# A change to a kernel

A Trainium2 kernel in Tile for eight cores. Each change is traced through the code before it is run; then its result is given, and at the end why.

## The inputs

From the reference program:

~~~python
D_MODEL = 2048
BATCH = 1
SEQ = 256
DEPTH = 1
DEC_BATCH = 1
DEC_SEQ = 256
PAST_LEN = 128
D_MIX = D_MODEL
W_RG = D_MIX // 2
RG_BLOCKS = 4
RG_BS = W_RG // RG_BLOCKS
RG_C = 8.0
CONV_W = 4
CONV_LEFT = 2
GLA_HEADS = 4
GLA_DV = (D_MIX - W_RG) // GLA_HEADS
GLA_DK = GLA_DV // 2
GK_RANK = 16
GATE_NORM = 16.0
CHUNK = 64
D_FF = 4 * D_MODEL
EPS = 1e-6
QK_W = GLA_HEADS * GLA_DK
V_W = GLA_HEADS * GLA_DV
P_IN = 2 * W_RG + 2 * QK_W + 2 * V_W + 2 * GK_RANK
kernel_name = 'hymba_style_rglru_gla_encoder'
_drawn_inputs = setup_float32
def setup_float32(seed: int = 0) -> dict:
    key = jax.random.key(0)
    ks = jax.random.split(key, 32)
    f32 = jnp.float32
    def nrm(k, shape, scale):
        return scale * jax.random.normal(k, shape, f32)
    def gain(k, n):
        return 1.0 + 0.05 * jax.random.normal(k, (DEPTH, n), f32)
    def lam(k):
        u = jax.random.uniform(k, (DEPTH, W_RG), f32, 0.9, 0.999)
        sg = u ** (1.0 / RG_C)
        return jnp.log(sg) - jnp.log1p(-sg)
    return {
        'x_prompt': jax.random.normal(ks[0], (BATCH, SEQ, D_MODEL), f32),
        'x_sample': jax.random.normal(ks[1], (DEC_BATCH, DEC_SEQ, D_MODEL), f32),
        'norm_mix_pre': gain(ks[2], D_MODEL),
        'w_in': nrm(ks[3], (DEPTH, D_MODEL, P_IN), D_MODEL ** -0.5),
        'rg_conv_w': nrm(ks[4], (DEPTH, CONV_W, W_RG), CONV_W ** -0.5),
        'rg_conv_b': nrm(ks[5], (DEPTH, W_RG), 0.02),
        'rg_a_w_fwd': nrm(ks[6], (DEPTH, RG_BLOCKS, RG_BS, RG_BS), RG_BS ** -0.5),
        'rg_a_b_fwd': nrm(ks[7], (DEPTH, W_RG), 0.02),
        'rg_i_w_fwd': nrm(ks[8], (DEPTH, RG_BLOCKS, RG_BS, RG_BS), RG_BS ** -0.5),
        'rg_i_b_fwd': nrm(ks[9], (DEPTH, W_RG), 0.02),
        'rg_lambda_fwd': lam(ks[10]),
        'rg_a_w_bwd': nrm(ks[11], (DEPTH, RG_BLOCKS, RG_BS, RG_BS), RG_BS ** -0.5),
        'rg_a_b_bwd': nrm(ks[12], (DEPTH, W_RG), 0.02),
        'rg_i_w_bwd': nrm(ks[13], (DEPTH, RG_BLOCKS, RG_BS, RG_BS), RG_BS ** -0.5),
        'rg_i_b_bwd': nrm(ks[14], (DEPTH, W_RG), 0.02),
        'rg_lambda_bwd': lam(ks[15]),
        'gla_gk_w_fwd': nrm(ks[16], (DEPTH, GK_RANK, QK_W), GK_RANK ** -0.5),
        'gla_gk_b_fwd': nrm(ks[17], (DEPTH, QK_W), 0.1),
        'gla_gk_w_bwd': nrm(ks[18], (DEPTH, GK_RANK, QK_W), GK_RANK ** -0.5),
        'gla_gk_b_bwd': nrm(ks[19], (DEPTH, QK_W), 0.1),
        'gla_norm': gain(ks[20], GLA_DV),
        'w_out': nrm(ks[21], (DEPTH, D_MIX, D_MODEL), D_MIX ** -0.5),
        'norm_mix_post': gain(ks[22], D_MODEL),
        'norm_ffn_pre': gain(ks[23], D_MODEL),
        'w_up': nrm(ks[24], (DEPTH, D_MODEL, D_FF), D_MODEL ** -0.5),
        'w_down': nrm(ks[25], (DEPTH, D_FF, D_MODEL), D_FF ** -0.5),
        'norm_ffn_post': gain(ks[26], D_MODEL),
    }
def setup_float32(seed=0):
    import zlib
    import numpy as np
    out = dict(_drawn_inputs(seed))
    spreads = {}
    factors = {'rg_a_b_fwd': 40.523,
     'rg_i_b_fwd': 23.885,
     'rg_a_b_bwd': 42.371,
     'rg_i_b_bwd': 21.993,
     'gla_gk_b_fwd': 3.536,
     'gla_gk_b_bwd': 3.623}
    for name, (base, spread) in spreads.items():
        noise = np.random.default_rng([zlib.crc32(name.encode()), seed]).standard_normal(out[name].shape)
        drawn = base * np.exp(spread * noise) if base else spread * noise
        out[name] = __import__('jax').numpy.asarray(drawn.astype(out[name].dtype))
    for name, factor in factors.items():
        out[name] = (out[name] * factor).astype(out[name].dtype)
    return out
def setup_inputs():
    return {k: jnp.asarray(v).astype(jnp.bfloat16) for k, v in setup_float32(0).items()}
~~~

## The kernel

This version passes the check below. Parts that the changes do not touch are left out, as marked.

~~~python
import ml_dtypes
import numpy as np
import concourse.bass as bass
from concourse import mybir
F32 = mybir.dt.float32
BF = mybir.dt.bfloat16
ACT = mybir.ActivationFunctionType
OP = mybir.AluOpType
G8 = [list(range(8))]
D = 2048
EPS = 1e-6
NB = ("core_a", "core_b")
ALL = ("core_a", "core_b", "hbm")
def input_shard_spec():
    s = {
        "rg_conv_w": (None, None, NB),
        "rg_conv_b": (None, NB),
        "gla_gk_w_fwd": (None, None, NB),
        "gla_gk_w_bwd": (None, None, NB),
        "gla_gk_b_fwd": (None, NB),
        "gla_gk_b_bwd": (None, NB),
        "w_up": (None, None, ALL),
        "w_down": (None, ALL, None),
    }
    for d in ("fwd", "bwd"):
        s["rg_a_w_" + d] = (None, NB, None, None)
        s["rg_i_w_" + d] = (None, NB, None, None)
        s["rg_a_b_" + d] = (None, NB)
        s["rg_i_b_" + d] = (None, NB)
        s["rg_lambda_" + d] = (None, NB)
# ... lines 31 to 41 stand in the diff
    for j in range(128):
        for i in range(128):
            if j // 64 == i // 64:
# ... lines 45 to 59 stand in the diff
    pid = nc.partition_id()
    n256 = (pid // 2) * 256
    n128 = (pid // 2) * 128
    s_id = pid & 1
    xs = [ins["x_prompt"], ins["x_sample"]]
    cm_d = nc.inline_tensor(_consts(), name="c_cm")
    ET = mybir.EngineType
    with tc.sbuf_pool(name="sb", bufs=1) as pool, tc.sbuf_pool(name="wk", bufs=2) as wk, \
            tc.psum_pool(name="pm", bufs=5) as pm, tc.psum_pool(name="pt", bufs=2) as pt, \
            tc.psum_pool(name="ps", bufs=1) as ps, \
            tc.manual_schedule(engines={ET.PE, ET.Activation, ET.DVE, ET.Pool, ET.SP}):
        def sb(shape, dt, name, tag=None):
            return pool.tile(shape, dt, name=name, tag=tag or name)
        def mm_tile():
            return pm.tile([128, 512], F32, name="mm")
        prm_r = [sb([12, 128], BF, "prm_r%d" % i) for i in range(2)]
        r0 = 0
        prm_ops = []
        def prow_load(ap, n):
            nonlocal r0
            prm_ops.append((r0, n, ap))
            r0 += n
            return r0 - n
        def rows(nm):
            return ins[nm][0].rearrange("(m c) -> m c", c=128)
        i_cw = prow_load(ins["rg_conv_w"][0].rearrange("j (m c) -> (j m) c", c=128), 8)
        i_cb = prow_load(rows("rg_conv_b"), 2)
        i_gkb, i_ab, i_lam = [], [], []
        for d in ("fwd", "bwd"):
            i_gkb.append(prow_load(rows("gla_gk_b_" + d), 1))
        for d in ("fwd", "bwd"):
            i_ab.append(prow_load(rows("rg_a_b_" + d), 2))
            prow_load(rows("rg_i_b_" + d), 2)
        for d in ("fwd", "bwd"):
            i_lam.append(prow_load(rows("rg_lambda_" + d), 2))
# ... lines 95 to 103 stand in the diff
        P.dma_start(out=prow[:], in_=ins["norm_mix_pre"][0].rearrange("(r c) -> r c", c=128))
        P.dma_start(out=gkw[0:16, 0, :], in_=ins["gla_gk_w_fwd"][0])
        P.dma_start(out=gkw[16:32, 1, :], in_=ins["gla_gk_w_bwd"][0])
        for i, (a, n, ap) in enumerate(prm_ops):
            (S if i < 3 else P).dma_start(out=prm_r[a // 12][a % 12:a % 12 + n, :], in_=ap)
        rgw = [sb([128, 2, 256], BF, "rgw%d" % i) for i in range(4)]
        def load_rgw(i):
            nm = "rg_%s_w_%s" % (("a", "i")[i % 2], ("fwd", "bwd")[i // 2])
            Q.dma_start(out=rgw[i][:], in_=ins[nm][0, 0].rearrange("(k p) c -> p k c", p=128))
        x_sb = sb([128, 2, D], BF, "x_sb")
        w_in = ins["w_in"][0].rearrange("(k p) c -> p k c", p=128)
        def load_x(s):
            for a in range(2):
                Q.dma_start(out=x_sb[:, a, :], in_=xs[s][0, a * 128:(a + 1) * 128, :], cond=(s_id == s))
        def win(off, n, name, eng=Q):
            t = sb([128, 16, n], BF, name)
            eng.dma_start(out=t[:], in_=w_in[:, :, off])
            return t
        load_x(0)
        load_x(1)
        w_lr = win(bass.ds(5120, 32), 32, "w_lr", S)
        w_rx = win(bass.ds(n256, 256), 256, "w_rx", S)
# ... lines 126 to 134 stand in the diff
            load_rgw(i)
        w_gt = win(bass.ds(n256 + 1024, 256), 256, "w_gt")
        Q.dma_start(out=w_qk[:, 1], in_=w_in[:, :, bass.ds(n128 + 2560, 128)])
# ... lines 138 to 144 stand in the diff
                        in_=xs[s][0, bass.ds(pid * 32, 32), :].rearrange("(h t) (j f) -> (t j) h f", h=2, j=4))
        w_o = sb([128, 4, D], BF, "w_o")
        wod = ins["w_out"][0]
        for h in range(2):
            Q.dma_start(out=w_o[:, 2 * h:2 * h + 2, :],
                        in_=wod[bass.ds(n256 + 1024 * h, 256), :].rearrange("(k p) c -> p k c", p=128))
        w_u = sb([128, 16, 1024], BF, "w_u")
        wud = ins["w_up"][0].rearrange("(k p) c -> p k c", p=128)
        def load_wu(eng, c):
            eng.dma_start(out=w_u[:, :, c * 256:(c + 1) * 256], in_=wud[:, :, c * 256:(c + 1) * 256])
        for c in range(2):
            load_wu(Q, c)
        epsb = sb([128, 1], F32, "epsb")
        V.memset(epsb[:], EPS)
        oneb = sb([128, 1], F32, "oneb")
        V.memset(oneb[:], 16.0 + 2.0 ** -19)
        dum = sb([128, 1], F32, "dum")
        S.activation(dum[:], epsb[:], ACT.Abs_reciprocal_sqrt)
        onesf = sb([128, 128], F32, "onesf")
        V.memset(onesf[:], 1.0)
        onesb = sb([128, 128], BF, "onesb")
        V.memset(onesb[:], 1.0)
        ones1 = sb([128, 256], F32, "ones1")
        V.memset(ones1[:], 1.0)
        PC = sb([128, 2, 257], F32, "PC")
        V.memset(PC[:, :, 0:1], 0.0)
        xp = sb([128, 2, 259], BF, "xp")
        V.memset(xp[:, :, 0:2], 0.0)
        V.memset(xp[:, :, 258:259], 0.0)
        identf = sb([128, 128], F32, "identf")
        V.tensor_copy(identf[:], ident)
        wpT = sb([128, 16], F32, "wpT")
        t0 = ps.tile([128, 16], BF, name="small")
        T.transpose(t0[:], prow[:], ident[0:16, 0:16])
        V.tensor_copy(wpT[:], t0[:])
        xT = sb([128, 16, 256], BF, "xT")
        ss = sb([128, 2], F32, "ss")
        tps = [pm.tile([128, 4, 2, 128], BF, name="mm") for _ in range(4)]
        for a in range(2):
            for g in range(4):
                for k in range(4):
                    kk = g * 4 + k
                    T.transpose(tps[g][:, k, a, :], x_sb[:, a, kk * 128:(kk + 1) * 128], ident)
                V.tensor_tensor(xT[:, g * 4:g * 4 + 4, a * 128:(a + 1) * 128], tps[g][:, :, a, :],
                                wpT[:, g * 4:g * 4 + 4].unsqueeze(2).to_broadcast([128, 4, 128]), OP.mult)
            junk = wk.tile([128, D], BF, name="part")
            S.activation(junk[:], x_sb[:, a, :], ACT.Square, accum_out=ss[:, a:a + 1])
        rt = sb([128, 2], F32, "rt")
        S.activation(rt[:], ss[:], ACT.Abs_reciprocal_sqrt, bias=epsb[:], scale=1.0 / D)
        S.activation(dum[:], epsb[:], ACT.Exp)
        def proj(w, m0, m, ps_out):
            for k in range(16):
                T.matmul(ps_out, w[:, k, m0:m0 + m], xT[:, k, :], start=(k == 0), stop=(k == 15))
        def half(m):
            return slice(m * 256, (m + 1) * 256)
        pl = pt.tile([32, 256], F32, name="tp")
        proj(w_lr, 0, 32, pl[:])
        prm = sb([128, 24], F32, "prm")
        def prm_load(i):
            t1 = ps.tile([128, 12], BF, name="small")
            T.transpose(t1[:], prm_r[i][:], ident[0:12, 0:12])
            V.tensor_copy(prm[:, i * 12:i * 12 + 12], t1[:])
        prm_load(0)
        cdg = sb([128, 8, 128], BF, "cdg")
        for i in range(8):
            V.tensor_scalar(cdg[:, i, :], ident, prm[:, i_cw + i:i_cw + i + 1], None, OP.mult)
        px = mm_tile()
        proj(w_rx, 0, 128, px[:, half(0)])
        dg = sb([128, 2, 128], F32, "dg")
        rbp = ps.tile([128, 256], F32, name="small")
        for a in range(2):
            V.tensor_scalar(dg[:, a, :], identf[:], rt[:, a:a + 1], None, OP.mult)
            T.matmul(rbp[:, a * 128:(a + 1) * 128], onesf[:], dg[:, a, :], start=True, stop=True)
        rb = sb([128, 256], F32, "rb")
        V.tensor_copy(rb[:], rbp[:])
        lrT = sb([32, 256], BF, "lrT")
        V.tensor_tensor(lrT[:], pl[:], rb[0:32, :], OP.mult)
        proj(w_rx, 128, 128, px[:, half(1)])
        V.tensor_tensor(xp[:, :, 2:258], px[:].rearrange("p (m t) -> p m t", m=2),
                        rb[:].unsqueeze(1).to_broadcast([128, 2, 256]), OP.mult)
# ... lines 225 to 227 left out
        pg = mm_tile()
        for d in range(2):
            T.matmul(pg[:, half(d)], gkw[:, d, :], lrT[:], start=True, stop=True)
        yb = sb([128, 516], F32, "yb")
        ya = sb([128, 516], F32, "ya")
        for d in range(2):
            V.tensor_scalar(yb[:, half(d)], pg[:, half(d)], prm[:, i_gkb[d]:i_gkb[d] + 1], None, OP.add)
        V.tensor_copy(yb[:, 512:516], prm[:, i_lam[0]:i_lam[0] + 4])
        S.activation(ya[:], yb[:], ACT.Abs)
        S.activation(ya[:], ya[:], ACT.Exp, scale=-1.0)
        S.activation(ya[:], ya[:], ACT.Ln, bias=1.0)
        S.activation(dum[:], epsb[:], ACT.Exp)
        pq = mm_tile()
        proj(w_q, 0, 128, pq[:, 0:256])
        pc = mm_tile()
        xc = sb([128, 2, 256], BF, "xc")
        for m in range(2):
            for j in range(4):
                T.matmul(pc[:, half(m)], cdg[:, j * 2 + m, :], xp[:, m, j:j + 256], start=(j == 0), stop=(j == 3))
        qk = sb([128, 2, 256], F32, "qk")
        V.scalar_tensor_tensor(qk[:, 0, :], pq[:, 0:256], 128 ** -0.5, rb[:], OP.mult, OP.mult)
        for m in range(2):
            V.tensor_scalar(xc[:, m, :], pc[:, half(m)], prm[:, i_cb + m:i_cb + m + 1], None, OP.add)
        V.scalar_tensor_tensor(yb[:], yb[:], 0.0, ya[:], OP.min, OP.subtract)
        hc = sb([128, 4], F32, "hc")
        V.tensor_scalar(hc[:], yb[:, 512:516], 4.0, None, OP.mult)
        for d in range(2):
            V.tensor_tensor_scan(PC[:, d, 1:257], ones1[:], yb[:, half(d)], 0.0, OP.mult, OP.add)
        Rr = sb([128, 2, 2, 128], F32, "Rr")
        refs = PC[:, :, 64:193:128].unsqueeze(3).to_broadcast([128, 2, 2, 128])
        P.tensor_tensor(Rr[:, 0], PC[:, 0, 1:257].rearrange("p (b t) -> p b t", b=2), refs[:, 0], OP.subtract)
        P.tensor_tensor(Rr[:, 1], refs[:, 1], PC[:, 1, 0:256].rearrange("p (b t) -> p b t", b=2), OP.subtract)
        cx = sb([128, 2, 2], F32, "cx")
        V.tensor_tensor(cx[:], PC[:, :, 128:193:64], PC[:, :, 64:129:64], OP.subtract)
        gz = sb([128, 2, 256], BF, "gz")
        gw = sb([128, 2, 256], BF, "gw")
        pgt0 = mm_tile()
        proj(w_gt, 0, 128, pgt0[:, 0:256])
        V.scalar_tensor_tensor(gz[:, 0, :], pgt0[:, 0:256], -1.0, rb[:], OP.mult, OP.mult)
        rg_all = sb([128, 12, 256], F32, "rg_all")
        a_t, rs_t, ix_t = rg_all[:, 0:4], rg_all[:, 4:8], rg_all[:, 8:12]
        ths = []
        th_all = sb([128, 4, 2, 256], F32, "th_all", tag="hall0")
        for c in range(4):
            d, m = c // 2, c % 2
            pr = mm_tile()
            th = th_all[:, c]
            for g in range(2):
                for k in range(2):
                    T.matmul(pr[:, half(g)], rgw[d * 2 + g][:, k, m * 128:(m + 1) * 128], xc[:, k, :],
                             start=(k == 0), stop=(k == 1))
            for g in range(2):
                S.activation(th[:, g, :], pr[:, half(g)], ACT.Tanh, scale=0.5,
                             bias=hb_[:, d * 4 + g * 2 + m:d * 4 + g * 2 + m + 1])
            ths.append(th)
            V.scalar_tensor_tensor(ix_t[:, c], th[:, 1, :], 1.0, xc[:, m, :], OP.add, OP.mult)
        for c in range(4):
            S.activation(a_t[:, c], ths[c][:, 0, :], ACT.Exp, scale=hc[:, c:c + 1], bias=hc[:, c:c + 1])
            P.tensor_tensor(rs_t[:, c], a_t[:, c], a_t[:, c], OP.mult)
        pgt1 = mm_tile()
        proj(w_gt, 128, 128, pgt1[:, 0:256])
        V.scalar_tensor_tensor(gz[:, 1, :], pgt1[:, 0:256], -1.0, rb[:], OP.mult, OP.mult)
        V.tensor_tensor(gw[:], gz[:], gz[:], OP.mult)
        V.tensor_scalar(gw[:], gw[:], 0.044715, 1.0, OP.mult, OP.add)
        V.tensor_tensor(gw[:], gw[:], gz[:], OP.mult)
        EF_t = sb([128, 2, 2, 256], F32, "EF", tag="hall0")
        EF = [EF_t[:, i] for i in range(2)]
        FF = [sb([128, 2, 256], BF, "FF%d" % i) for i in range(2)]
        FX = [[sb([128, 128], BF, "FX%d%d" % (i, d)) for d in range(2)] for i in range(2)]
        for i in range(2):
            S.activation(EF[i], Rr[:].rearrange("p d b t -> p d (b t)"), ACT.Exp, scale=(1.0 - 2 * i) / 16)
        S.activation(cx[:], cx[:], ACT.Exp, scale=1.0 / 16)
        def factors(i, eng):
            eng.tensor_tensor(FF[i][:], qk[:, i, :].unsqueeze(1).to_broadcast([128, 2, 256]), EF[i], OP.mult)
            for d in range(2):
                blk = 1 - d if i == 0 else d
                eng.tensor_scalar(FX[i][d][:], FF[i][:, d, blk * 128:blk * 128 + 128], cx[:, d, blk:blk + 1], None, OP.mult)
        factors(0, P)
        S.activation(gw[:], gw[:], ACT.Tanh, scale=-0.7978845608028654)
        sz = sb([128, 2, 256], BF, "sz")
        st = sb([128, 2, 256], BF, "st")
        psgs = []
        for m in range(2):
            psg = mm_tile()
            proj(w_g, m * 128, 128, psg[:, 0:256])
            psgs.append(psg)
        V.tensor_tensor(sz[:, 0, :], psgs[0][:, 0:256], rb[:], OP.mult)
        S.activation(st[:, 0, :], sz[:, 0, :], ACT.Tanh, scale=0.5)
        for c in range(4):
            V.scalar_tensor_tensor(ix_t[:, c], rs_t[:, c], 1.0, ix_t[:, c], OP.subtract, OP.mult)
        V.scalar_tensor_tensor(gw[:], gw[:], 1.0, gz[:], OP.add, OP.mult)
        V.tensor_tensor(sz[:, 1, :], psgs[1][:, 0:256], rb[:], OP.mult)
        S.activation(st[:, 1, :], sz[:, 1, :], ACT.Tanh, scale=0.5)
        S.activation(dum[:], epsb[:], ACT.Abs_reciprocal_sqrt)
# ... lines 322 to 328 stand in the diff
        V.tensor_copy(prm2[:], t2_[:])
        wfT = prm2[:, 0:16]
        gnh = sb([128, 2], F32, "gnh")
        V.tensor_scalar(gnh[:], prm2[:, 16:18], 0.5, None, OP.mult)
        pk = mm_tile()
        proj(w_k, 0, 128, pk[:, 0:256])
        V.scalar_tensor_tensor(st[:], st[:], 1.0, sz[:], OP.add, OP.mult)
        V.tensor_tensor(qk[:, 1, :], pk[:, 0:256], rb[:], OP.mult)
        factors(1, V)
        A = [sb([128, 256], BF, "A%d" % j) for j in range(2)]
        mm = lambda o, l, r: T.matmul(o, l, r, start=True, stop=True)
        def scores(blk):
            qF, kF, qB, kB = [FF[i][:, d, blk * 128:(blk + 1) * 128] for d, i in ((0, 0), (0, 1), (1, 0), (1, 1))]
            pa = pt.tile([128, 192], F32, name="tp")
            mm(pa[:, 64:128], kF, qF[:, 64:128])
            mm(pa[0:64, 0:64], kF[:, 0:64], qF[:, 0:64])
            mm(pa[64:128, 0:64], kB[:, 64:128], qB[:, 0:64])
            mm(pa[0:64, 128:192], kB[:, 0:64], qB[:, 0:64])
            mm(pa[64:128, 128:192], kB[:, 64:128], qB[:, 64:128])
            t2 = wk.tile([128, 64], BF, name="t2")
            dst = A[blk][:, blk * 128:(blk + 1) * 128]
            V.tensor_tensor(dst, pa[:, 0:128], maskX, OP.mult)
            V.tensor_tensor(t2[:], pa[:, 128:192], maskY, OP.mult)
            for h in range(2):
                dq = A[blk][h * 64:h * 64 + 64, blk * 128 + h * 64:blk * 128 + h * 64 + 64]
                V.tensor_tensor(dq, dq, t2[h * 64:h * 64 + 64, :], OP.add)
        vt = sb([128, 2, 256], BF, "vt")
        def vproj(a):
            pv = mm_tile()
            for k in range(16):
                T.matmul(pv[:, 0:256], xT[:, k, a * 128:(a + 1) * 128], w_v[:, k, :], start=(k == 0), stop=(k == 15))
            S.activation(vt[:, a, :], pv[:, 0:256], ACT.Copy, scale=rt[:, a:a + 1])
        us = {}
        def rg_u(d, m):
            c = d * 2 + m
            us[d, m] = wk.tile([128, 256], F32, name="u_", bufs=4)
            P.tensor_tensor(us[d, m][:], ix_t[:, c], rs_t[:, c], OP.mult)
        def rg_scan(m):
            for d in range(2):
                u, a_ = us[d, m], a_t[:, d * 2 + m]
                if d == 0:
                    V.tensor_tensor_scan(u[:], a_, u[:], 0.0, OP.mult, OP.add)
                else:
                    V.tensor_tensor_scan(u[:, ::-1], a_[:, ::-1], u[:, ::-1], 0.0, OP.mult, OP.add)
            hm = wk.tile([128, 256], F32, name="hsum")
            V.tensor_tensor(hm[:], us[0, m][:], us[1, m][:], OP.add)
            return hm
        mixT = sb([128, 4, 2, 8, 16], BF, "mixT")
        def tok(ap):
            return ap.rearrange("p (s h t) -> p s h t", s=8, h=2)
        def mix(i):
            return mixT[:, i, :, :, :].rearrange("p h s t -> p s h t")
        for m in range(2):
# ... lines 382 to 393 stand in the diff
        for d in range(2):
            j, i = (0, 1) if d == 0 else (1, 0)
            pa = mm_tile()
            T.matmul(pa[:, 0:128], FX[1][d][:], FX[0][d][:], start=True, stop=True)
            S.copy(A[j][:, i * 128:(i + 1) * 128], pa[:, 0:128])
        vproj(1)
        V.tensor_tensor(mix(0), tok(hm0[:]), tok(gw[:, 0, :]), OP.mult)
        hm1 = rg_scan(1)
        V.tensor_tensor(mix(1), tok(hm1[:]), tok(gw[:, 1, :]), OP.mult)
        po = mm_tile()
        for m in range(2):
            for j in range(2):
                T.matmul(po[:, half(m)], vt[:, j, m * 128:(m + 1) * 128], A[j][:], start=(j == 0), stop=(j == 1))
        osq = sb([128, 2, 256], BF, "osq")
        S.activation(osq[:], po[:].rearrange("p (m t) -> p m t", m=2), ACT.Square)
        pcsA = [mm_tile() for _ in range(4)]
        def wout(pcs, h, ks, c):
            for k in ks:
                T.matmul(pcs[c][:], mixT[:, k, h, :, :].rearrange("p s t -> p (s t)"),
                         w_o[:, k, c * 512:(c + 1) * 512], start=(k == 0), stop=(k == 3))
        for c in range(4):
            wout(pcsA, 0, (0,), c)
        pss = ps.tile([128, 256], F32, name="small")
        for m in range(2):
            T.matmul(pss[:], onesb[:], osq[:, m, :], start=(m == 0), stop=(m == 1))
        ro = sb([128, 256], F32, "ro")
        S.activation(ro[:], pss[:], ACT.Abs_reciprocal_sqrt, scale=1.0 / 256, bias=epsb[:])
        for c in range(4):
            wout(pcsA, 0, (1,), c)
        og = sb([128, 2, 256], F32, "og")
        for m in range(2):
            V.scalar_tensor_tensor(og[:, m, :], po[:, half(m)], gnh[:, m:m + 1], st[:, m, :], OP.mult, OP.mult)
        for m in range(2):
            V.tensor_tensor(mix(2 + m), tok(og[:, m, :]), tok(ro[:]), OP.mult)
        w_d = [sb([128, 8, 512], BF, "w_d%d" % c, tag=("w_gt", "w_g", "w_v", "xT")[c]) for c in range(4)]
# ... lines 429 to 436 stand in the diff
        def evac(i, out, in_):
            if i % 2:
                S.copy(out, in_)
            else:
                V.tensor_copy(out, in_)
        def a2a(cc, rcv, part, sem):
# ... lines 443 to 448 stand in the diff
            def mid_sel(h, js):
                if h not in pmx:
                    pmx[h] = pt.tile([128, 512], F32, name="tp")
                for j in js:
                    T.matmul(pmx[h][:], ZA[:, 3 - j:131 - j], rcvm_t[:, h, j * 512:(j + 1) * 512],
                             start=(j == 0), stop=(j == 3))
            def finish_mid(h):
                s1 = wk.tile([128, 1], F32, name="s1")
# ... lines 457 to 463 stand in the diff
                r1 = wk.tile([128, 1], F32, name="r1")
                S.activation(r1[:], pst[:], ACT.Abs_reciprocal_sqrt, scale=1.0 / D, bias=epsb[:])
                x1b = wk.tile([128, 512], BF, name="x1b")
                hT = sb([128, 2, 4, 2, 32], BF, "hT%d" % h)
                incs = []
                for qh in range(2):
                    cs = slice(qh * 256, qh * 256 + 256)
                    V.scalar_tensor_tensor(x1b[:, cs], tm[:, cs], r1[:], xres[:, h, cs], OP.mult, OP.add)
                    yield
                    tp = pt.tile([128, 2, 128], BF, name="tp")
                    for q in range(2):
                        T.transpose(tp[:, q, :], x1b[:, qh * 256 + q * 128:qh * 256 + q * 128 + 128], ident)
                    V.tensor_tensor(hT[:, qh].rearrange("p j q s -> p q j s"),
                                    tp[:].rearrange("p q (s j) -> p q j s", j=4),
                                    wfT.rearrange("p (j q) -> p q j", j=4)[:, qh * 2:qh * 2 + 2].unsqueeze(3)
                                    .to_broadcast([128, 2, 4, 32]), OP.mult)
# ... lines 480 to 498 stand in the diff
            for c in range(4):
                wout(pcsA, 0, (2, 3), c)
                evac(c, part[:, c * 512:(c + 1) * 512], pcsA[c][:])
                if c % 2:
                    incA.append(a2a(cc, rcvm_t[:, 0, hal[c // 2]], part[:, hal[c // 2]], sems[c // 2]))
            load_wu(P, 2)
            for i in range(2):
                cc.wait_inc(sems[i], incA[i], acquire=[rcvm_t[:, 0, hal[i]]])
            part = wk.tile([128, D], BF, name="part")
            for c in range(4):
                pcs = mm_tile()
                for k in range(4):
                    T.matmul(pcs[:], mixT[:, k, 1, :, :].rearrange("p s t -> p (s t)"),
                             w_o[:, k, c * 512:(c + 1) * 512], start=(k == 0), stop=(k == 3))
                if c == 3:
                    next(fin0)
                    next(fin0)
                    V.tensor_copy(part[:, 1536:1792], pcs[:, 0:256])
                    S.copy(part[:, 1792:2048], pcs[:, 256:512])
                else:
                    evac(c, part[:, c * 512:(c + 1) * 512], pcs[:])
                if c == 1:
                    mid_sel(0, (0, 1))
                if c == 2:
                    mid_sel(0, (2, 3))
            partB = part
            def up(pu, h, f, qh):
                for i in range(8):
                    k = (i // 2) * 4 + qh * 2 + i % 2
                    T.matmul(pu[:, 0:256], w_u[:, k, f * 128:(f + 1) * 128],
                             hall[h][:, qh, :, i * 32:(i + 1) * 32].rearrange("p r (s t) -> p s r t", s=2),
                             start=(qh == 0 and i == 0), stop=(qh == 1 and i == 7))
            def up_out(pu, h, f):
                rl = wk.tile([128, 256], F32, name="rl")
# ... lines 533 to 540 stand in the diff
            cc.wait_inc(sems[2], incB, acquire=[rcvm_t[:, 1]])
            pus = [mm_tile() for _ in range(4)]
            for f in range(4):
                up(pus[f], 0, f, 0)
            next(fin0, None)
            mid_sel(1, range(4))
            next(fin1)
            for f in range(4):
                up(pus[f], 0, f, 1)
                up_out(pus[f], 0, f)
                if f == 3:
                    for c in range(4):
                        load_wd(P, c)
                if f < 3:
                    next(fin1)
                if f == 2:
                    next(fin1)
            for h in range(2):
                for f in range(4 if h == 0 else 0, 8):
                    pu = mm_tile()
# ... lines 561 to 574 stand in the diff
                last = b == 3
                rcv = rcvd_t[h][:, s]
                waits[b] = []
                for c in range(4):
                    pd = mm_tile()
                    for k in range(8):
                        T.matmul(pd[:], uT[:, k, h, s * 128:(s + 1) * 128], w_d[c][:, k, :],
                                 start=(k == 0), stop=(k == 7))
                    cs = slice(c * 512, (c + 1) * 512)
                    if last and c == 3:
                        V.tensor_copy(part[:, 1536:1792], pd[:, 0:256])
                        S.copy(part[:, 1792:2048], pd[:, 256:512])
                    else:
                        evac(c, part[:, cs], pd[:])
                    if last and c % 2:
# ... lines 590 to 647 stand in the diff
~~~

## The check

Each version is built for the chip and then run in the instruction-level simulator with its race detector on. The run must end, and the outputs must be finite and agree with the reference within bounds. A version can fail by a data race, a semaphore race, a deadlock, NaN or inf, wrong values, a read of memory that it has not written, or a refusal by the build. The simulator fills memory that was never written with NaN and refuses most reads of bytes that still belong to an earlier tile. Tile gives a tile its slot at its first write; tiles of one tag take their slots in the order in which the code first writes them, while other ready work may be reordered; a deadlock over slots is found when the kernel is built.

## Change 1, to the kernel above

~~~diff
--- before.py
+++ after.py
@@ -31,11 +31,11 @@
     return s
 def _consts():
     ident = np.eye(128, dtype=np.float32)
-    z = np.zeros((128, 68), np.float32)
+    z = np.zeros((128, 136), np.float32)
     za = np.zeros((128, 132), np.float32)
     for p in range(128):
         r, t = p // 16, p % 16
-        z[p, t * 4 + 3] = 1
+        z[p, t * 8 + 7] = 1
         za[p, (r % 2) * 64 + t * 4 + 3] = 1
     mx = np.ones((128, 128), np.float32)
     my = np.zeros((128, 64), np.float32)
@@ -45,15 +45,10 @@
                 mx[j, i] = 1.0 if i >= j else 0.0
         for i in range(64):
             my[j, i] = 1.0 if i <= j % 64 else 0.0
-    bs = np.zeros((128, 128), np.float32)
-    for p in range(128):
-        for q in range(128):
-            if p // 4 == q // 4:
-                bs[p, q] = 1
-    eb = np.zeros((128, 128), np.float32)
-    for q in range(128):
-        eb[q % 4, q] = 1
-    return np.concatenate([ident, mx, my, z, za, bs, eb], 1).astype(ml_dtypes.bfloat16)
+    i = np.arange(128)
+    bs4 = (i[:, None] // 4 == i[None, :] // 4).astype(np.float32)
+    bs8 = (i[:, None] // 8 == i[None, :] // 8).astype(np.float32)
+    return np.concatenate([ident, mx, my, z, za, bs4, bs8], 1).astype(ml_dtypes.bfloat16)
 def kernel(tc, ins, outs):
     nc = tc.nc
     V, S, P, T, Q = nc.vector, nc.scalar, nc.gpsimd, nc.tensor, nc.sync
@@ -95,9 +90,9 @@
         assert r0 == 24
         idt = sb([128, 128], BF, "idt")
         P.dma_start(out=idt[:], in_=cm_d[:, 0:128])
-        cmb = sb([128, 776], BF, "cmb")
+        cmb = sb([128, 844], BF, "cmb")
         ident, maskX, maskY = idt[:], cmb[:, 128:256], cmb[:, 256:320]
-        Z, ZA = cmb[:, 320:388], cmb[:, 388:520]
+        Z, ZA = cmb[:, 320:456], cmb[:, 456:588]
         gkw = sb([32, 2, 128], BF, "gkw")
         V.memset(gkw[:], 0.0)
         prow = sb([16, 128], BF, "prow")
@@ -126,9 +121,6 @@
         prow2 = sb([18, 128], BF, "prow2")
         Q.dma_start(out=prow2[0:16, :], in_=rows("norm_ffn_pre"))
         Q.dma_start(out=prow2[16:18, :], in_=rows("gla_norm"))
-        wrow = sb([4, 2, 512], BF, "wrow")
-        for i, nm in enumerate(("norm_mix_post", "norm_ffn_post")):
-            Q.dma_start(out=wrow[:, i, :], in_=ins[nm][0].rearrange("(j f) -> j f", j=4))
         w_qk = sb([128, 2, 16, 128], BF, "w_q")
         Q.dma_start(out=w_qk[:, 0], in_=w_in[:, :, bass.ds(n128 + 2048, 128)])
         for i in range(4):
@@ -138,7 +130,13 @@
         w_q, w_k = w_qk[:, 0], w_qk[:, 1]
         w_g = win(bass.ds(n256 + 4096, 256), 256, "w_g")
         w_v = win(bass.ds(n256 + 3072, 256), 256, "w_v")
-        Q.dma_start(out=cmb[:, 128:776], in_=cm_d[:, 128:776])
+        Q.dma_start(out=cmb[:, 128:844], in_=cm_d[:, 128:844])
+        wpost = sb([128, 512], BF, "wpost")
+        for j in range(4):
+            Q.dma_start(out=wpost[j::4], in_=ins["norm_mix_post"][0:1, j * 512:(j + 1) * 512].to_broadcast([32, 512]))
+        wfin = sb([128, 256], BF, "wfin")
+        for j in range(8):
+            Q.dma_start(out=wfin[j::8], in_=ins["norm_ffn_post"][0:1, j * 256:(j + 1) * 256].to_broadcast([16, 256]))
         xres = sb([128, 2, 512], BF, "xres")
         for s in range(2):
             Q.dma_start(out=xres[s * 64:s * 64 + 64, :, :],
@@ -322,7 +320,9 @@
         for m in range(2):
             S.activation(rs_t[:, m::2], rs_t[:, m::2], ACT.Abs_reciprocal_sqrt, scale=-16.0, bias=oneb[:])
         bsum = sb([128, 128], F32, "bsum")
-        V.tensor_copy(bsum[:], cmb[:, 520:648])
+        V.tensor_copy(bsum[:], cmb[:, 588:716])
+        bsum8 = sb([128, 128], F32, "bsum8")
+        V.tensor_copy(bsum8[:], cmb[:, 716:844])
         prm2 = sb([128, 18], F32, "prm2")
         t2_ = ps.tile([128, 18], BF, name="small")
         T.transpose(t2_[:], prow2[:], ident[0:18, 0:18])
@@ -382,12 +382,6 @@
             for d in range(2):
                 rg_u(d, m)
         vproj(0)
-        wbc = sb([128, 2, 512], BF, "wbc")
-        for i in range(2):
-            pw = mm_tile()
-            T.matmul(pw[:], cmb[0:4, 648:776], wrow[:, i, :], start=True, stop=True)
-            S.copy(wbc[:, i, :], pw[:])
-        wpost, wfin = wbc[:, 0, :], wbc[:, 1, :]
         hm0 = rg_scan(0)
         scores(0)
         scores(1)
@@ -429,8 +423,8 @@
         wdd = ins["w_down"][0].rearrange("(k p) c -> p k c", p=128)
         def load_wd(eng, c):
             eng.dma_start(out=w_d[c][:], in_=wdd[:, :, c * 512:(c + 1) * 512])
-        x1 = sb([128, 2, 512], F32, "x1")
-        e2 = sb([128, 2], F32, "e2")
+        x1 = sb([128, 4, 256], F32, "x1")
+        e2 = sb([128, 4], F32, "e2")
         hall = [sb([128, 2, 8, 256], BF, "hall%d" % h, tag=("hall0", "rg_all")[h]) for h in range(2)]
         rcvm_t = sb([128, 2, D], BF, "rcvm", tag="w_q")
         uT = sb([128, 8, 2, 256], BF, "uT", tag="x_sb")
@@ -443,6 +437,10 @@
             return cc.remote_dma_broadcast_einops(rcv, part, remote_sem=sem,
                                                   rearrange="R (S t) f -> S (R t) f", sizes={"t": 16})
         hal = (slice(0, 1024), slice(1024, 2048))
+        def keep_warm(n, rhs):
+            pw = mm_tile()
+            for _ in range(n):
+                T.matmul(pw[:], ident, rhs, start=True, stop=True)
         with tc.collective(replica_groups=G8, shared_outs=[rcvm_t[:], hall[0][:], hall[1][:]], sems=7) as cc:
             sems = list(cc.sems)
             pmx = {}
@@ -457,7 +455,7 @@
                 jk = wk.tile([128, 512], BF, name="jk")
                 S.activation(jk[:], pmx[h][:], ACT.Square, accum_out=s1[:])
                 tm = wk.tile([128, 512], F32, name="tm")
-                V.tensor_tensor(tm[:], pmx[h][:], wpost, OP.mult)
+                V.tensor_tensor(tm[:], pmx[h][:], wpost[:], OP.mult)
                 yield
                 pst = ps.tile([128, 1], F32, name="small")
                 T.matmul(pst[:], bsum[:], s1[:], start=True, stop=True)
@@ -480,19 +478,26 @@
                     incs.append(cc.remote_dma_broadcast_einops(
                         hall[h][:, qh], hT[:, qh].rearrange("p j q s -> p (j q s)"),
                         remote_sem=sems[3 + 2 * h + qh], repeat="R p f -> S p R f"))
-                V.scalar_tensor_tensor(x1[:, h, :], tm[:], r1[:], xres[:, h, :], OP.mult, OP.add)
-                s2 = wk.tile([128, 1], F32, name="s2")
-                S.activation(jk[:], x1[:, h, :], ACT.Square, accum_out=s2[:])
+                x1h = sb([128, 512], F32, "x1h%d" % h, tag=("qk", "Rr")[h])
+                V.scalar_tensor_tensor(x1h[:], tm[:], r1[:], xres[:, h, :], OP.mult, OP.add)
+                for s in range(2):
+                    for c in range(2):
+                        Q.dma_start(out=x1[c::2, h * 2 + s, :], in_=x1h[s * 64:s * 64 + 64, c * 256:(c + 1) * 256])
                 yield
                 for qh in range(2):
                     cc.wait_inc(sems[3 + 2 * h + qh], incs[qh], acquire=[hall[h][:, qh]])
                 yield
-                pst2 = ps.tile([128, 1], F32, name="small")
-                T.matmul(pst2[:], bsum[:], s2[:], start=True, stop=True)
-                ms = wk.tile([128, 1], F32, name="ms")
+            def stat_mid():
+                s2 = wk.tile([128, 4], F32, name="s2")
+                jk = wk.tile([128, 512], BF, name="jk")
+                for b in range(4):
+                    S.activation(jk[:, 0:256], x1[:, b, :], ACT.Square, accum_out=s2[:, b:b + 1])
+                pst2 = ps.tile([128, 4], F32, name="small")
+                T.matmul(pst2[:], bsum8[:], s2[:], start=True, stop=True)
+                ms = wk.tile([128, 4], F32, name="ms")
                 V.tensor_scalar(ms[:], pst2[:], 1.0 / D, EPS, OP.mult, OP.add)
                 V.tensor_tensor(ms[:], ms[:], ms[:], OP.mult)
-                V.tensor_scalar(e2[:, h:h + 1], ms[:], EPS, None, OP.mult)
+                V.tensor_scalar(e2[:], ms[:], EPS, None, OP.mult)
             fin0 = finish_mid(0)
             part = wk.tile([128, D], BF, name="part")
             incA = []
@@ -533,8 +538,11 @@
                 S.activation(rl, pu[:, 0:256], ACT.Relu)
                 V.tensor_tensor(uT[:, f, h, :], rl, rl, OP.mult)
             fin1 = finish_mid(1)
-            for _ in range(2):
-                next(fin0)
+            keep_warm(3, w_o[:, 0, 0:512])
+            next(fin0)
+            keep_warm(3, w_o[:, 0, 0:512])
+            next(fin0)
+            keep_warm(5, w_o[:, 0, 0:512])
             incB = a2a(cc, rcvm_t[:, 1], partB[:], sems[2])
             next(fin0)
             load_wu(P, 3)
@@ -561,14 +569,15 @@
                     up(pu, h, f, 0)
                     up(pu, h, f, 1)
                     up_out(pu, h, f)
-                    if h == 0 and f == 4:
-                        next(fin1, None)
+                    if h == 1 and f == 5:
+                        stat_mid()
         rcvd_t = [sb([128, 2, D], BF, "rcvd%d" % h, tag=("w_rx", "w_q")[h]) for h in range(2)]
-        yall_t = sb([128, 8192], BF, "yall", tag="w_o")
-        with tc.collective(replica_groups=G8, shared_outs=[rcvd_t[0][:], rcvd_t[1][:], yall_t[:]], sems=10) as cc:
+        yall = sb([128, 4, 8, 256], BF, "yall", tag="w_o")
+        with tc.collective(replica_groups=G8, shared_outs=[rcvd_t[0][:], rcvd_t[1][:], yall[:]], sems=10) as cc:
             sems = list(cc.sems)
             waits = {}
             pfs = {}
+            outd = [outs[i][0].rearrange("(r h t) (j f) -> h (t j) r f", h=2, t=16, j=8) for i in range(2)]
             def down(h, s, hooks):
                 part = wk.tile([128, D], BF, name="part")
                 b = h * 2 + s
@@ -590,58 +599,67 @@
                         sem = sems[3 + c // 2]
                         waits[b].append((sem, a2a(cc, rcv[:, hal[c // 2]], part[:, hal[c // 2]], sem), rcv[:, hal[c // 2]]))
                     elif c == 3:
-                        waits[b].append((sems[b], a2a(cc, rcv, part[:], sems[b]), rcv))
-                    if c in hooks:
-                        hooks[c]()
-            def arrive(b):
+                        rv = rcv.rearrange("p (r f) -> p r f", r=8)
+                        waits[b].append((sems[b], cc.remote_dma_broadcast_einops(
+                            rv, part[:], remote_sem=sems[b],
+                            rearrange="R (S t) (j f) -> S (t j) R f", sizes={"t": 16, "j": 8}), rcv))
+                    for fn in hooks.get(c, ()):
+                        fn()
+            def reduce_(b):
                 for sem, n_, ap in waits[b]:
                     cc.wait_inc(sem, n_, acquire=[ap])
-            def rows_of(s):
-                return slice(s * 64, s * 64 + 64)
-            def sel(h, s):
-                rw = rows_of(s)
-                pf = pt.tile([128, 512], F32, name="tp")
-                arrive(h * 2 + s)
-                for j in range(4):
-                    T.matmul(pf[rw, :], Z[:, 3 - j:67 - j], rcvd_t[h][:, s, j * 512:(j + 1) * 512],
-                             start=(j == 0), stop=(j == 3))
+                rcv = rcvd_t[b // 2][:, b % 2]
+                if b == 3:
+                    pf = pt.tile([128, 256], F32, name="tp")
+                    for j in range(8):
+                        T.matmul(pf[:], Z[:, 7 - j:135 - j], rcv[:, j * 256:(j + 1) * 256], start=(j == 0), stop=(j == 7))
+                    f_ = pf[:]
+                else:
+                    ta, tb = [wk.tile([128, 512], F32, name="tm") for _ in range(2)]
+                    V.tensor_tensor(ta[:], rcv[:, 0:512], rcv[:, 512:1024], OP.add)
+                    V.tensor_tensor(tb[:], rcv[:, 1024:1536], rcv[:, 1536:2048], OP.add)
+                    V.tensor_tensor(ta[:], ta[:], tb[:], OP.add)
+                    fs = wk.tile([128, 256], F32, name="rl")
+                    V.tensor_tensor(fs[:], ta[:, 0:256], ta[:, 256:512], OP.add)
+                    f_ = fs[:]
                 s1 = wk.tile([128, 1], F32, name="s1")
                 jk = wk.tile([128, 512], BF, name="jk")
-                S.activation(jk[rw, :], pf[rw, :], ACT.Square, accum_out=s1[rw, :])
-                tm = wk.tile([128, 512], F32, name="tm")
-                V.tensor_tensor(tm[rw, :], pf[rw, :], wfin[rw, :], OP.mult)
-                pfs[h, s] = s1, tm
-            def norm(h, s):
-                rw = rows_of(s)
-                s1, tm = pfs[h, s]
+                S.activation(jk[:, 0:256], f_, ACT.Square, accum_out=s1[:])
+                tmf = wk.tile([128, 256], F32, name="tmf")
+                V.tensor_tensor(tmf[:], f_, wfin[:], OP.mult)
+                pfs[b] = s1, tmf
+            def norm(b):
+                s1, tmf = pfs[b]
                 pst = ps.tile([128, 1], F32, name="small")
-                T.matmul(pst[rw, :], bsum[rw, rw], s1[rw, :], start=True, stop=True)
+                T.matmul(pst[:], bsum8[:], s1[:], start=True, stop=True)
                 r1 = wk.tile([128, 1], F32, name="r1")
-                S.activation(r1[rw, :], pst[rw, :], ACT.Abs_reciprocal_sqrt, scale=1.0 / D, bias=e2[rw, h:h + 1])
-                y = wk.tile([128, 512], BF, name="y")
-                pfs[h, s] = []
-                n_ = 2 if (h, s) == (1, 1) else 1
+                S.activation(r1[:], pst[:], ACT.Abs_reciprocal_sqrt, scale=1.0 / D, bias=e2[:, b:b + 1])
+                y = wk.tile([128, 256], BF, name="y")
+                V.scalar_tensor_tensor(y[:], tmf[:], r1[:], x1[:, b, :], OP.mult, OP.add)
+                pfs[b] = y
+            def send(b):
+                y = pfs[b]
+                n_ = 2 if b == 3 else 1
+                pfs[b] = []
                 for i in range(n_):
-                    cs = slice(i * 512 // n_, (i + 1) * 512 // n_)
-                    V.scalar_tensor_tensor(y[rw, cs], tm[rw, cs], r1[rw, :], x1[rw, h, cs], OP.mult, OP.add)
-                    sem = sems[5 + h * 2 + s + i]
-                    dst = yall_t[rw, h * 4096:h * 4096 + 4096].rearrange(
-                        "p (i r f) -> p i r f", i=n_, r=8)[:, i]
-                    pfs[h, s].append((sem, cc.remote_dma_broadcast_einops(dst, y[rw, cs], remote_sem=sem,
-                                                                          repeat="R p f -> S p R f"), dst, cs))
-            def store(h, s):
-                for sem, n_, dst, cs in pfs[h, s]:
+                    rw = slice(i * 128 // n_, (i + 1) * 128 // n_)
+                    dst = yall[rw, b]
+                    pfs[b].append((sems[5 + b + i], cc.remote_dma_broadcast_einops(
+                        dst, y[rw, :], remote_sem=sems[5 + b + i], repeat="R p f -> S p R f"), dst, rw))
+            def store(b):
+                for sem, n_, dst, rw in pfs[b]:
                     cc.wait_inc(sem, n_, acquire=[dst])
-                    Q.dma_start(out=outs[s][0].rearrange("(r h t) (j f) -> h (t j) r f", h=2, t=16, j=4)[h][:, :, cs], in_=dst)
-            def hooks(h, s):
-                return {1: lambda: sel(h, s), 2: lambda: norm(h, s)}
+                    Q.dma_start(out=outd[b % 2][b // 2][rw], in_=dst)
+            L = lambda fn, b: (lambda: fn(b))
             down(0, 0, {})
-            down(0, 1, hooks(0, 0))
-            store(0, 0)
-            down(1, 0, hooks(0, 1))
-            store(0, 1)
-            down(1, 1, hooks(1, 0))
-            store(1, 0)
-            sel(1, 1)
-            norm(1, 1)
-            store(1, 1)
+            down(0, 1, {1: [L(reduce_, 0)], 2: [L(norm, 0)]})
+            send(0)
+            down(1, 0, {1: [L(reduce_, 1), L(store, 0)], 2: [L(norm, 1)]})
+            send(1)
+            down(1, 1, {1: [L(reduce_, 2), L(store, 1)], 2: [L(norm, 2), L(send, 2)]})
+            store(2)
+            keep_warm(7, w_d[0][:, 0, :])
+            reduce_(3)
+            norm(3)
+            send(3)
+            store(3)
~~~

### Trace

1. The diff in order.
 - `_consts`: `z` becomes 136 wide with ones at `t*8+7`. `bs4` and `bs8` replace `bs` and `eb`.
 - `cmb` is 844 wide, with new `Z`/`ZA` offsets.
 - `wrow` is removed. `wpost` [128,512] and `wfin` [128,256] are loaded by strided DMAs on SP, and the matmul that built `wbc` is gone.
 - `bsum8` is added.
 - `x1` is [128,4,256] and `e2` is [128,4].
 - `keep_warm` uses a "mm" PSUM slot.
 - `finish_mid` writes `x1h` (tags "qk", "Rr") and four DMAs move it into `x1`. The statistics move to `stat_mid`.
 - In the second collective, b<3 uses a new einops layout and a VectorE sum, and b=3 uses eight matmuls. `norm`, `send` and `store` are split, and `yall` is [128,4,8,256].

2. Constants. 128+128+64+136+132+128+128 = 844. The slices 320:456, 456:588, 588:716 and 716:844 match that order. The `cmb[0:4, 648:776]` reader is removed together with `eb`. In `Z[:, 7-j:135-j]`, column q is one where 7-j+q = 8t+7, so q = 8t+j. For j=0 the slice is 7:135 and for j=7 it is 0:128, both inside 136. The ones land at partition (t j).

3. Weights. Row q of `wbc` held block q%4. `wpost[j::4]` gives 32 rows, all with block j, and j=0..3 covers 128 partitions. `wfin[j::8]` gives 16 rows per j, j=0..7, with block q%8. Steps over partitions are in dim 0 of a DMA, not of a compute operand. A source may repeat, and each destination element is named once. All rows are written before `finish_mid` or `reduce_` reads them.

4. Does `x1` hold the right rows? `x1h` row s*64+4t+j4, column block c, goes to `x1[c::2, h*2+s]`. Its row is 2(4t+j4)+c = 8t+(2*j4+c), which is (t j8). For h=0, s=0, c=0 partitions 0,2..126 are written; c=1 fills the odd ones; h=1, s=1 fills b=3. The four blocks are complete before `stat_mid`. Tile orders these ordinary DMAs against the readers. `x1h` takes 2048 bytes, equal to `qk` and `Rr`. Those last serve `factors(1, V)` and the `EF` activations, which come earlier.

5. Generator steps. `finish_mid` yields after `tm`, once in each qh, after the `x1` DMAs, and after the waits: five yields. `fin0` gets two at c==3, two between `keep_warm` calls and one after `incB`; its `next(fin0, None)` then ends it. `fin1` gets one, then f=0, f=1, and two at f=2, so it reaches the fifth yield with its waits issued. Dropping the old `next(fin1, None)` skips only code that has left the generator. `stat_mid` at h==1, f==5 comes after all of these, and the first reader of `e2` is `norm(0)` later.

6. Could the hall waits be lost? Both `wait_inc` calls for `sems[3+2*h+qh]` precede yield five, and that step is reached for each h, before the `up` calls that read `hall[h]`.

7. `keep_warm`. `ident` [128,128] against `w_o[:, 0, 0:512]` or `w_d[0][:, 0, :]` gives [128,512] F32, one bank. Each call starts and stops its own group on TensorE in order, and no engine reads it. The pools hold 5+2+1 = 8 banks. The earlier `pcs` and `pd` tiles each have an evacuation, so the slot wait has an end. `w_o` is last read here in the first collective, before `yall` takes its tag; the last `keep_warm` reads `w_d[0]`, which still lives.

8. b<3 exchange. `part` is [128,2048] with rows (S t). `"R (S t) (j f) -> S (t j) R f"` with t=16, j=8 yields [128, 8, 256], matching `rv`. Is the transfer legal? On the source, j is a free-dim step and t a partition step; the target merges them into 128 partitions. The Trainium skill's DMA engine page warns that an SBUF side whose later dimension steps whole partitions mis-addresses, except a destination walked through a shape register. If the helper splits the target as t, j, f, the warning applies; if it emits separate pieces, or uses that exempt form, it does not. The helper's lowering is not printed, so this stays an exposure rather than a fault.

9. Sum for b<3. `rv` column r*256+f holds sender r. `ta` adds columns 0:512 and 512:1024 (r=0,1 with 2,3) and `tb` adds r=4,5 with 6,7. Their sum holds two blocks, and `fs` adds the halves, so all eight senders count once. Arithmetic is F32. The two "tm" slots are both taken by `ta` and `tb`; the earlier `tm` readers are the x1h instructions, and neither tile waits for something behind it. `fs` shares "rl" with the same 1024 bytes.

10. b=3. The `last` branch keeps rows (R t) in two column halves with `sems[3]` and `sems[4]`. Both are waited before the eight matmuls accumulate into one bank, started at j=0 and stopped at j=7. The result is (t j) by 256, the same as b<3.

11. Semaphores. Receives use 0,1,2 and 3,4; sends use 5+b+i: 5,6,7,8,9. The total is ten, each with one meaning. Every core sends b before it waits for b. `send(0)` precedes `store(0)`, `send(1)` precedes `store(1)`, and `send(2)` sits in the c=2 hook before `store(2)`. No cross-core cycle appears.

12. Outputs. `"(r h t) (j f) -> h (t j) r f"` has strides t 2048 and j 256, and 8*256 = 2048, so (t j) merges. `outd[b % 2][b // 2]` is [128,8,256]; for b=3 the `rw` halves pair `yall[rw, 3]` with the same output rows. `y` has two slots; b=2 reuses that of b=0 after its send.

13. Space. Removed: 2048 for `wrow`, 2048 for `wbc`, and 1024 for `y`. Added: 136, 1024, 512, 512 and 2048 for `tmf`. The total shrinks.

14. Statistics. `bsum8` sums eight partitions of one token, for x1 and for f. `bias=e2[:, b:b+1]` uses the same (t j) partition and b. The matmul operands are F32 with a [128,1] or [128,4] output.

15. Weighing. No printed line gives a fault. The riskiest access is the SBUF exchange of step 8, whose shapes are closed by `rv = rcv.rearrange("p (r f) -> p r f", r=8)`, though its lowering is unseen; a refusal or misplaced data there would be the first failure. A pass is the likelier forecast.

Verdict before the run: it passes the check (chance of passing: 77 in 100).

### Result

The version passed the check.

## Why change 1 passed

A near version read memory that it had not written, or went out of bounds:

~~~text
concourse.bass_interp.WorkerFailure: Worker process crashed during simulation: 1 (exit code 1), 2 (exit code 1), 3 (exit code 1), 4 (exit code 1), 5 (exit code 1), 6 (exit code 1), 7 (exit code 1), 8 (exit code 1)
Worker 1 raised ValueError: wpost_169: access pattern [[2048, 32], [1, 2048]] at element offset 0, with 2-byte elements, spans bytes [0, 4096) of each partition, counted from the tensor's first byte there, but the tensor's bytes there are [0, 1024). On trn2 a run past the end does not wrap into the next partition: it lands on whatever is allocated after the tensor in the same one. Keep the access inside the tensor, or allocate one tensor that covers the whole range
[cut]
~~~

From that version to this one:

~~~diff
--- before.py
+++ after.py
@@ -133,9 +133,9 @@
         Q.dma_start(out=cmb[:, 128:844], in_=cm_d[:, 128:844])
         wpost = sb([128, 512], BF, "wpost")
-        Q.dma_start(out=wpost[:].rearrange("(a j) f -> a j f", j=4),
-                    in_=ins["norm_mix_post"][0].rearrange("(j f) -> j f", j=4).unsqueeze(0).to_broadcast([32, 4, 512]))
+        for j in range(4):
+            Q.dma_start(out=wpost[j::4], in_=ins["norm_mix_post"][0:1, j * 512:(j + 1) * 512].to_broadcast([32, 512]))
         wfin = sb([128, 256], BF, "wfin")
-        Q.dma_start(out=wfin[:].rearrange("(a j) f -> a j f", j=8),
-                    in_=ins["norm_ffn_post"][0].rearrange("(j f) -> j f", j=8).unsqueeze(0).to_broadcast([16, 8, 256]))
+        for j in range(8):
+            Q.dma_start(out=wfin[j::8], in_=ins["norm_ffn_post"][0:1, j * 256:(j + 1) * 256].to_broadcast([16, 256]))
         xres = sb([128, 2, 512], BF, "xres")
         for s in range(2):
~~~

The easiest place to break was the new broadcast of the two norm weights into interleaved partitions. `wbc` had been built by a matmul, with block q%4 in row q; now DMAs must put block j in every fourth (or eighth) partition.

The near version wrote `wpost[:].rearrange("(a j) f -> a j f", j=4)`. There j steps one whole row of 512 elements, and with f it becomes one run of 4*512 = 2048 elements. The message prints exactly that: `[[2048, 32], [1, 2048]]`, bytes [0, 4096) per partition against the tensor's [0, 1024).

The rule, in the Trainium skill's DMA engine page, is that an SBUF-side DMA takes its partition from dim 0 alone; later steps run on inside the same partition, and the message says the same of a run past the tensor's end.

`wpost[j::4]` keeps it: dim 0 steps four rows with count 32, and each row is one run of 512 elements, 1024 bytes. Four such DMAs cover 128 partitions. `wfin[j::8]` does the same with 16 rows of 256 elements, 512 bytes, eight times. The near version's `wfin` form breaks the same rule, but the message names only `wpost`, so its own failure is not shown. The new `x1[c::2, h * 2 + s, :]` destinations also step partitions in dim 0 only.

The trace in hindsight. The forecast was right. Step 3 decided it: partition steps of `wpost[j::4]` and `wfin[j::8]` stand in dim 0, and 4*32 and 8*16 rows both cover 128 partitions. Step 15 ranked the remote exchange as riskier, though the near version failed on the weight load.

Step 9 is false in "the earlier `tm` readers are the x1h instructions": the `x1b` instructions read `tm` too, and for `reduce_(1)` and `reduce_(2)` the earlier users of those slots are the adds of the previous reduction. The slots still come free, so its conclusion stands.

Step 8 left the lowering of the `(t j)` exchange open because the helper is not printed. The pass settles that doubt for the simulator, not for a chip.

To carry over. When a DMA replicates rows into interleaved SBUF partitions, check that the partition step is in dim 0 and each later run fits the tensor's row; split the load into one DMA per residue rather than viewing it as `(a j) f -> a j f`.
